# Two transformer layers: mixed attention, dense feed-forward, banded attention, routed experts

A Trainium2 kernel in Tile, and a series of changes to it. Each change is traced through the code, then its result is given.

The kernel keeps 256 tokens of width 1024 in `x` and runs two layers, the second ending in eight experts with two picks per token. Weights stream through a ring of raw buffers; the experts' gate and up products run on the Tensor engine into PSUM banks that `banks` hands out of `spin`, and the Scalar and Vector engines empty them. Each expert takes up to 64 tokens in a main path and up to 32 more in an overflow path under `arm`, a runtime test of the expert's count against `MAIN`; a later loop repeats the experts for counts above `CAP`. Expert results are spread back to token rows by matmuls with the transposed dispatch, held in views of a `room` tile. Waits follow the recorded tile accesses, and `in_order` adds compile-time edges that keep the issue order on the compute engines.

## The inputs

The reference program's inputs, by name, type and shape:

~~~text
x: float32 [1, 256, 1024]
positions: int32 [1, 256]
ev_attn_norm: float32 [1, 1024]
ev_w_in: float32 [1, 1024, 3072]
ev_q_norm: float32 [1, 64]
ev_k_norm: float32 [1, 64]
ev_lambda_q1: float32 [1, 64]
ev_lambda_k1: float32 [1, 64]
ev_lambda_q2: float32 [1, 64]
ev_lambda_k2: float32 [1, 64]
ev_subln: float32 [1, 128]
ev_w_out: float32 [1, 1024, 1024]
ev_ffn_norm: float32 [1, 1024]
ev_w_gate: float32 [1, 1024, 2816]
ev_w_up: float32 [1, 1024, 2816]
ev_w_down: float32 [1, 2816, 1024]
od_attn_norm: float32 [1, 1024]
od_w_qkv: float32 [1, 1024, 3072]
od_q_norm: float32 [1, 64]
od_k_norm: float32 [1, 64]
od_rel_bias: float32 [1, 16, 257]
od_w_out: float32 [1, 1024, 1024]
od_ffn_norm: float32 [1, 1024]
od_router: float32 [1, 1024, 8]
od_we_gate: float32 [1, 8, 1024, 3584]
od_we_up: float32 [1, 8, 1024, 3584]
od_we_down: float32 [1, 8, 3584, 1024]
~~~

## The kernel

This version passes the check below. Parts that the changes do not touch are left out, as marked.

~~~python
import math
from collections import deque
from contextlib import ExitStack, contextmanager
import concourse.bass as bass
import concourse.tile as tile
from concourse import mybir
from concourse._compat import with_exitstack
F32 = mybir.dt.float32
F32R = mybir.dt.float32r
BF = mybir.dt.bfloat16
I32 = mybir.dt.int32
U32 = mybir.dt.uint32
AF = mybir.ActivationFunctionType
OP = mybir.AluOpType
AX = mybir.AxisListType
EngineType = mybir.EngineType
P = 128
D = 1024
S = 256
T = S // P
KB = D // P
HD = 64
N_DF = 4
FFD = 2816
NE = 8
FFE = 3584
EPS = 1e-6
THETA = 500000.0
ROT = 16
NEG = -1.0e38
LAM_INIT = 0.8 - 0.6 * math.exp(-0.3 * 0)
REL_W = 384
SCALE = HD ** -0.5
C_GA0, C_GF0, C_GA1, C_GF1, C_HG, C_DG, C_FREQ, C_RG, C_LAM, C_SUB, C_END = 0, 8, 16, 24, 32, 34, 36, 44, 76, 332, 460
RAW_A, RAW_B, SPLIT = 7, 6, 5
MAIN, OV = 64, 32
GROUPS = P // OV
CAP = MAIN + OV
@with_exitstack
def kernel_body(ctx: ExitStack, tc: tile.TileContext, A: dict, out: bass.AP):
    nc = tc.nc
    consts = ctx.enter_context(tc.tile_pool(name="consts", bufs=1))
    raws = ctx.enter_context(tc.tile_pool(name="raws", bufs=RAW_A))
    wsp = ctx.enter_context(tc.tile_pool(name="wsp", bufs=SPLIT))
    sm = ctx.enter_context(tc.tile_pool(name="sm", bufs=2))
    wide = ctx.enter_context(tc.tile_pool(name="wide", bufs=1))
    psm = ctx.enter_context(tc.tile_pool(name="psm", bufs=2, space=bass.MemoryType.PSUM))
    def mm(o, lhsT, rhs, start, stop):
        nc.tensor.matmul(o, lhsT, rhs, start=start, stop=stop, skip_group_check=True)
    def act_set(name):
        return tc.keep_in_program_order(nc.scalar.preload_act_table_set(name)).ins
    def bank(tag):
        return psm.tile([P, 512], F32, name=tag)
    z_at = [0]
    def ztile():
        z_at[0] += 1
        return bank("za" if z_at[0] % 2 else "zb")
    ring = deque([(raws, "raw")] * RAW_A)
    once = set()
    def raw_tile():
        pool, tag = ring.popleft()
        if tag not in once:
            ring.append((pool, tag))
        return pool.tile([P, 4, 512], F32, name=tag)
    def split_tile():
        w = wsp.tile([P, 2, 2, 512], F32R, name="w")
        return w[:, 0], w[:, 1]
# ... lines 68 to 80 left out
    def load_rows(w, r0, nr, pieces=1):
        raw = []
        for k in range(0, nr, 2):
            r = raw_tile()
            s = 2 // pieces
            for i in range(0, 2, s):
                nc.sync.dma_start(r[:, 2 * i:2 * i + 2 * s].rearrange("p (f h) c -> p f (h c)", h=2),
                                  w[r0 + (k + i) * P:r0 + (k + i + s) * P, :].rearrange("(f p) c -> p f c", p=P))
            raw.append(r)
        return raw
    def load_halves(w, r0):
        raw = []
        for h in range(2):
            r = raw_tile()
            s = 2 - h
            for i in range(0, 4, s):
                nc.sync.dma_start(r[:, i:i + s], w[r0 + i * P:r0 + (i + s) * P, h * 512:(h + 1) * 512]
                                  .rearrange("(f p) c -> p f c", p=P))
            raw.append(r)
        return raw
    class Blocks:
        def __init__(self, raw):
            self.raw = raw
            self.parts = {}
        def ready(self, i, step=2):
            if i not in self.parts:
                r = self.raw[i // 2][:, 2 * (i % 2):2 * (i % 2) + 2]
                hi, lo = split_tile()
                for b in range(0, 2, step):
                    s = slice(b, b + step)
                    nc.scalar.activation(hi[:, s], r[:, s], AF.Copy)
                    nc.vector.tensor_tensor(lo[:, s], r[:, s], hi[:, s].bitcast(F32), op=OP.subtract)
                self.parts[i] = hi, lo
        def all(self):
            for i in range(2 * len(self.raw)):
                self.ready(i)
            return self
        def __getitem__(self, b):
            self.ready(b // 2)
            hi, lo = self.parts[b // 2]
            return hi[:, b % 2], lo[:, b % 2]
    class Feed:
        def __init__(self, loads):
            self.loads, self.raw, self.parts, self.at = iter(loads), [], [], 0
# ... lines 125 to 136 left out
        def take(self, ahead=SPLIT - 1):
            self.fill(self.at + ahead)
            self.at += 1
            return self.parts[self.at - 1]
    COMPUTE = (EngineType.PE, EngineType.Activation, EngineType.DVE)
    @contextmanager
    def in_order():
# ... lines 144 to 150 left out
        for i in traced[start:]:
            branch = "Conditional" in type(i).__name__
            for engine in COMPUTE if branch else (i.engine,):
                if engine not in COMPUTE:
                    continue
                if engine in last:
                    tc.add_manual_dep(i, last[engine], mybir.DependencyInfo(
                        mybir.DependencyClass.NoSync, mybir.DependencyReason.DATA), reason="in order")
                last[engine] = i.name
    def mm3(o, xx, wb, start, stop):
        (xh, xl), (wh, wl) = xx, wb
        mm(o, xh, wh, start, False)
        mm(o, xl, wh, False, False)
        mm(o, xh, wl, False, stop)
    w_in, w_out = A["ev_w_in"][0], A["ev_w_out"][0]
    x = consts.tile([P, T, D], F32, name="x")
    cst = consts.tile([P, C_LAM], F32, name="cst")
    posr = consts.tile([P, T], I32, name="posr")
# ... lines 169 to 172 left out
    def load_x(a, b):
        nc.sync.dma_start(x[:, :, a:b], A["x"][:, a:b].rearrange("(t p) c -> p t c", p=P))
    def load_first(a, b):
        nc.sync.dma_start(first[a // 4][:, a % 4:(b - 1) % 4 + 1],
                          w_in[a * P:b * P, 1536:2048].rearrange("(kb p) c -> p kb c", p=P))
# ... lines 178 to 185 left out
    wr16 = consts.tile([P, KB, 2 * NE], F32R, name="wr16")
    ident = consts.tile([P, P], F32, name="ident")
# ... lines 188 to 190 left out
    def rstd_of(ss, n, w, scale=1.0, name="ry"):
        a = sm.tile([P, T * 8], F32, name="ra")[:, :w]
        y = sm.tile([P, T * 8], F32, name=name)[:, :w]
        u = sm.tile([P, T * 8], F32, name="ru")[:, :w]
# ... lines 195 to 202 left out
    def split_from(hi, lo, src):
        nc.scalar.activation(hi, src, AF.Copy)
        nc.vector.tensor_tensor(lo, src, hi.bitcast(F32), op=OP.subtract)
    class Norm:
        def __init__(self, gcol):
            self.hT = [wide.tile([P, KB, S], F32R, name="hT" + s) for s in "hl"]
            self.ss = sm.tile([P, T, 2], F32, name="xss")
            self.gcol = gcol
        def turn(self, kbs):
            for k in kbs[::2]:
                pt = bank("tr").rearrange("p (b s) -> p b s", b=2)
                for b in range(2):
                    for t in range(T):
                        nc.tensor.transpose(pt[:, b, t * P:(t + 1) * P], x[:, t, (k + b) * P:(k + b + 1) * P], ident)
                g = [cst[:, self.gcol + k + b:self.gcol + k + b + 1] for b in range(2)]
                for b in range(2):
                    nc.scalar.activation(self.hT[0][:, k + b], pt[:, b], AF.Copy, scale=g[b])
                for b in range(2):
                    last = nc.vector.scalar_tensor_tensor(self.hT[1][:, k + b], pt[:, b], g[b],
                                                          self.hT[0][:, k + b].bitcast(F32), op0=OP.mult, op1=OP.subtract)
            return last.ins
        def squares(self, h, pool, tag, bufs=1):
            for t in range(T):
                sq = pool.tile([P, 512], F32, name="xsq", tag=tag, bufs=bufs)
                nc.scalar.activation(sq, x[:, t, h * 512:h * 512 + 512], AF.Square, accum_out=self.ss[:, t, h:h + 1])
        def rstd(self):
            ss = sm.tile([P, T], F32, name="xs")
            nc.vector.tensor_tensor(ss, self.ss[:, :, 0], self.ss[:, :, 1], op=OP.add)
            self.rx = rstd_of(ss, D, T, name="rx")
        def __getitem__(self, i):
            t, kb = i
            return self.hT[0][:, kb, t * P:(t + 1) * P], self.hT[1][:, kb, t * P:(t + 1) * P]
    def trans_split(src, nkb, parts):
        for kb in range(0, nkb, 2):
            pt = bank("tr").rearrange("p (b s) -> p b s", b=2)
            for b in range(2):
                for t in range(T):
                    nc.tensor.transpose(pt[:, b, t * P:(t + 1) * P], src[:, t, (kb + b) * P:(kb + b + 1) * P], ident)
            split_from(parts[0][:, kb:kb + 2], parts[1][:, kb:kb + 2], pt)
    def trans_keep(src, dst, scale):
        for b in range(0, 4, 2):
            pt = bank("tr").rearrange("p (b s) -> p b s", b=2)
            for i in range(2):
                for t in range(T):
                    nc.tensor.transpose(pt[:, i, t * P:(t + 1) * P], src[:, t, (b + i) * P:(b + i + 1) * P], ident)
            nc.scalar.activation(dst[:, b:b + 2, :], pt, AF.Copy, scale=scale)
    LOW, HIGH = range(0, KB // 2), range(KB // 2, KB)
# ... lines 250 to 259 left out
    def head_start(norm):
        return [(0, LOW), lambda: norm.turn(HIGH), (1, LOW), (0, HIGH), (1, HIGH)]
    def rows_half(acc, h, aT, wb, fs, start, stop):
        for i, (fa, fw) in enumerate(fs):
            for t in range(T):
                ts = slice(t * P, (t + 1) * P)
                mm3(acc[h][t], (aT[0][:, fa, ts], aT[1][:, fa, ts]), wb[2 * fw + h], start and i == 0,
                    stop and i == len(fs) - 1)
    def residual(acc, h):
        for t in range(T):
            s = slice(h * 512, h * 512 + 512)
            nc.vector.tensor_tensor(x[:, t, s], x[:, t, s], acc[h][t], op=OP.add)
# ... lines 272 to 282 left out
    SEG = ((0, P), (P, S))
    def oT_tiles():
        return [wide.tile([P, KB, S], F32R, name="oT" + s) for s in "hl"]
    def four(oT, i):
        return [o[:, 4 * i:4 * i + 4] for o in oT]
    oT = oT_tiles()
    with ExitStack() as ph:
        act = ph.enter_context(tc.tile_pool(name="act0", bufs=1, reuse_waits="tile"))
        norm = Norm(C_GA0)
        def consts_late():
            lv = late[:, 0:256].rearrange("p (a d) -> p a d", d=HD)
            lp = act.tile([P, 2, HD], F32, name="lp")
            ls = act.tile([P, 2], F32, name="ls")
# ... lines 296 to 299 left out
            nlam = act.tile([P, 1], F32, name="nlam")
            nc.vector.tensor_tensor(nlam, ls[:, 1:2], ls[:, 0:1], op=OP.subtract)
            nc.vector.tensor_scalar(nlam, nlam, -LAM_INIT, None, op0=OP.add)
            subg = act.tile([P, 2 * HD], F32, name="subg")
            nc.vector.tensor_scalar(subg, late[:, C_SUB - C_LAM:C_SUB - C_LAM + 2 * HD], 1.0 - LAM_INIT, None, op0=OP.mult)
            return nlam, subg
        def keep(o, dst):
            for t in range(T):
                nc.vector.tensor_scalar(dst[:, t], o[t], norm.rx[:, t:t + 1], None, op0=OP.mult)
        def head_squares(o):
            ss = sm.tile([P, T, 8], F32, name="hss")
            for t in range(T):
                sq = act.tile([P, 512], F32, name="hsq", tag="sq")
                nc.scalar.activation(sq, o[t], AF.Square, scale=norm.rx[:, t:t + 1])
                nc.vector.tensor_reduce(ss[:, t], sq.rearrange("p (h d) -> p h d", d=HD), axis=AX.X, op=OP.add)
            return ss.rearrange("p t h -> p (t h)")
        dq = act.tile([P, 2, T, 512], F32, name="dq", tag="n8")
        def diff_prep(o, m, r):
# ... lines 318 to 321 left out
            rp = act.tile([P, 4, T, 8, 8], F32, name="rp", tag="e", bufs=2)
# ... lines 323 to 331 left out
        dqT = act.tile([P, 4, S], F32, name="dqT")
        dkT = act.tile([P, 4, S], F32, name="dkT")
        qT = act.tile([P, 4, S], F32, name="qT")
        kT = act.tile([P, 4, S], F32, name="kT")
        def diff_scores(hh):
# ... lines 337 to 346 left out
            mx = sm.tile([P, 2, T], F32, name="mx", bufs=4)
            sums = sm.tile([P, 2, T], F32, name="sums", bufs=4)
            e = act.tile([P, 2, 384], F32, name="e", bufs=2)
# ... lines 350 to 366 left out
            wT = act.tile([P, 384], F32, name="dwT", tag="w384", bufs=9)
            nc.scalar.activation(wT, pt[:, :384], AF.Copy)
            return wT
        od = act.tile([P, T, 512], F32, name="od", tag="n4")
        oss = act.tile([P, T, N_DF], F32, name="oss")
        def diff_out(hh, wT):
# ... lines 373 to 378 left out
            for t in range(T):
                osq = act.tile([P, P], F32, name="osq", tag="sq")
                nc.scalar.activation(osq, ov[:, t * P:(t + 1) * P], AF.Square, accum_out=oss[:, t, hh:hh + 1])
        def diff_norm():
            r = rstd_of(oss.rearrange("p t h -> p (t h)"), P, T * N_DF).rearrange("p (t h) -> p t h", t=T)
            for t in range(T):
                for hh in range(N_DF):
                    c = slice(hh * P, hh * P + P)
                    nc.vector.scalar_tensor_tensor(od[:, t, c], od[:, t, c], r[:, t, hh:hh + 1], subg,
                                                   op0=OP.mult, op1=OP.mult)
        def stick_scores(h):
# ... lines 390 to 396 left out
            e = act.tile([P, 384], F32, name="se", bufs=2)
# ... lines 398 to 401 left out
            ee = act.tile([P, 2, 384], F32R, name="see", bufs=2)
# ... lines 403 to 406 left out
            w = act.tile([P, 384], F32, name="sw", tag="w384", bufs=9)
            nc.scalar.activation(w, zv, AF.Exp)
            return w
        def stick_out(hp, ws):
            ov = bank("tr")
            for kb, (a, b) in enumerate(((0, S), (S, 384))):
                for j in range(2):
                    c = slice((2 * hp + j) * HD, (2 * hp + j + 1) * HD)
                    mm(ov[j * HD:(j + 1) * HD, kb * P:S], vs[:, kb, c], ws[j][:, a:b], kb == 0, kb == 1)
            split_from(oT[0][:, hp], oT[1][:, hp], ov[:, :S])
        with in_order():
            wb = Blocks(first)
            warm = act.tile([P, 512], BF, name="warm", tag="sq")
# ... lines 420 to 435 left out
        cmask = act.tile([P, 64], BF, name="cmask")
        nc.vector.memset(cmask, 0.0)
        nc.vector.memset(cmask[0:64], NEG)
        smask = act.tile([P, P], BF, name="smask")
# ... lines 440 to 442 left out
        part = act.tile([P, 2, P], F32, name="part")
# ... lines 444 to 446 left out
        both = act.tile([P, 2, P], F32R, name="both")
        nc.gpsimd.tensor_copy(both, part)
        suf, negones = both[:, 0], both[:, 1]
        identb = act.tile([P, P], BF, name="identb")
        nc.gpsimd.tensor_copy(identb, ident)
        late = act.tile([P, C_END - C_LAM], F32, name="late")
        nc.sync.dma_start(late, A["small"][:, C_LAM:])
        with tc.issue_after(turned[0]):
            posf = act.tile([P, T], F32, name="posf")
            nc.vector.tensor_copy(posf, posr)
            ang = act.tile([P, T, 8], F32, name="ang")
# ... lines 458 to 462 left out
            for nm, sh in (("cos", 0.25), ("sin", 0.0)):
                kf = act.tile([P, T, 8], F32, name="kf")
                ki = act.tile([P, T, 8], I32, name="ki")
                r = act.tile([P, T, 8], F32, name="rr")
# ... lines 467 to 474 left out
                cs[nm] = act.tile([P, T, 8], F32, name=nm)
                tc.keep_in_program_order(nc.scalar.activation(cs[nm], r, AF.Sin))
        logs = act_set("natural_log_exp_and_others")
        rot = act.tile([P, 2, 4, T, 8], F32, name="rot")
# ... lines 479 to 482 left out
        dg = act.tile([P, 2], F32, name="dg")
# ... lines 484 to 494 left out
        qn = act.tile([P, T, 512], F32, name="qn", tag="n4")
# ... lines 496 to 500 left out
        kn = act.tile([P, T, 512], F32, name="kn", tag="n4")
# ... lines 502 to 507 left out
        vv = act.tile([P, 2, T, 512], F32, name="vv", tag="n8")
# ... lines 509 to 526 left out
    with ExitStack() as ph:
        act = ph.enter_context(tc.tile_pool(name="act1", bufs=1, reuse_waits="tile"))
# ... lines 529 to 531 left out
        def gate_up(c0, n, plan=None):
            a = act.tile([P, T, 512], F32, name="a", bufs=2)
# ... lines 534 to 550 left out
            aT = [act.tile([P, 4, S], F32R, name="aT" + s, bufs=2) for s in "hl"]
# ... lines 552 to 566 left out
    with ExitStack() as ph:
        act = ph.enter_context(tc.tile_pool(name="act2", bufs=1, reuse_waits="tile"))
        hg = act.tile([P, 2], F32, name="hg")
# ... lines 570 to 572 left out
        wr = act.tile([P, KB, NE], F32, name="wr")
        nc.scalar.dma_start(wr, A["router"])
        split_from(wr16[:, :, 0:NE], wr16[:, :, NE:], wr)
        def band_scores(pr, qT, kT, rq):
            hp = pr % 4
            rb = act.tile([P, 2, S], F32, name="rb", bufs=2)
# ... lines 579 to 588 left out
            e = act.tile([P, 2, 384], F32, name="e", bufs=2)
            mx = sm.tile([P, 2, T], F32, name="mx", bufs=4)
            sums = sm.tile([P, 2, T], F32, name="sums", bufs=4)
            eTs = []
            for j in range(2):
# ... lines 594 to 606 left out
                eT = act.tile([P, 384], F32, name="eT", bufs=8)
# ... lines 608 to 610 left out
        def band_out(pr, eTs, v):
            hp = pr % 4
            ov = bank("tr")
            cs = [slice((2 * hp + j) * HD, (2 * hp + j + 1) * HD) for j in range(2)]
            for j in range(2):
                mm(ov[j * HD:(j + 1) * HD, 0:S], v[:, 0, cs[j]], eTs[j][:, 0:S], True, False)
            for j in range(2):
                mm(ov[j * HD:(j + 1) * HD, P:S], v[:, 1, cs[j]], eTs[j][:, S:384], False, True)
            split_from(oT[0][:, pr], oT[1][:, pr], ov[:, :S])
        QT, KT, RQ, V, E = {}, {}, {}, {}, {}
        def qk(half, plan=None):
            n8 = act.tile([P, 2, T, 512], F32, name="qkn", tag="n8")
            QT[half] = act.tile([P, 4, S], F32, name="qT")
            KT[half] = act.tile([P, 4, S], F32, name="kT")
# ... lines 625 to 635 left out
            nc.vector.tensor_tensor(k4, k4, r.rearrange("p (t h) -> p t h", t=T)[:, :, :, None]
                                    .to_broadcast([P, T, 8, HD]), op=OP.mult)
            def turn():
                trans_keep(n8[:, 1], KT[half], hg[:, 1:2])
            return turn
        def vv(half):
            V[half] = act.tile([P, T, 512], F32, name="v")
            keep(products(norm, Blocks(load_cols([(w_qkv, 2 * D + half * 512, 512)]))), V[half])
        def scores(prs):
            for pr in prs:
                E[pr] = band_scores(pr, QT[pr // 4], KT[pr // 4], RQ[pr // 4])
# ... lines 647 to 662 left out
    def rows_all(acc, aT, wb, nf, start):
        for f in range(nf):
            for h in range(2):
                rows_half(acc, h, aT, wb, [(f, f)], start and f == 0, False)
# ... lines 667 to 669 left out
        def __init__(self, e, c0, n, i):
            self.e, self.c0, self.n, self.i = e, c0, n, i
            self.last = c0 + n == FFE
# ... lines 673 to 683 left out
    def piece():
        return raw_tile().rearrange("p a b -> p (a b)")
    def cols_piece(w, c0, n, k):
        nk = max(1, 2048 // n)
        def load():
            r = piece()[:, 0:nk * n].rearrange("p (k c) -> p k c", c=n)
            nc.sync.dma_start(r, w[k * P:(k + nk) * P, c0:c0 + n].rearrange("(kb p) c -> p kb c", p=P))
            return r
        return load
    def rows_piece(w, r0):
        def load():
            r = piece().rearrange("p (j c) -> p j c", j=2)
            nc.sync.dma_start(r, w[r0:r0 + 2 * P, :].rearrange("(p j) c -> p j c", j=2))
            return r
        return load
    def pieces_of():
        def downs(q):
            for r in range(q.c0, q.c0 + q.n, 2 * P):
                yield rows_piece(ed[q.e], r)
        for q, before in zip(chunks, [None] + chunks):
            for w in (eg[q.e], eu[q.e]):
                for k in range(0, KB, max(1, 2048 // q.n)):
                    yield cols_piece(w, q.c0, q.n, k)
            if before:
                yield from downs(before)
        yield from downs(chunks[-1])
    class Pieces:
        def __init__(self, loads, skip=0):
            self.loads, self.tiles = iter(loads), deque()
            for _ in range(skip):
                next(self.loads)
        def more(self, n):
            for _ in range(n):
                load = next(self.loads, None)
                if load:
                    self.tiles.append(load())
        def take(self, n):
            return [self.tiles.popleft() for _ in range(n)]
    with ExitStack() as ph:
        act = ph.enter_context(tc.tile_pool(name="act3", bufs=1, reuse_waits="tile"))
        rawb = ph.enter_context(tc.tile_pool(name="rawb", bufs=RAW_B, reuse_waits="tile"))
        iota8 = act.tile([P, 8], F32, name="iota8")
        nc.gpsimd.iota(iota8, pattern=[[1, 8]], base=0, channel_multiplier=0, allow_small_or_imprecise_dtypes=True)
        slots = act.tile([P, CAP], F32, name="slots")
        nc.gpsimd.iota(slots, pattern=[[1, CAP]], base=0, channel_multiplier=0, allow_small_or_imprecise_dtypes=True)
        both = act.tile([P, 2, P], BF, name="both", tag="disp", bufs=2)
        tri, ones = both[:, 0], both[:, 1]
        nc.gpsimd.memset(tri, 1.0)
        nc.gpsimd.affine_select(tri, tri, pattern=[[1, P]], compare_op=OP.is_gt, fill=0.0, base=0,
                                channel_multiplier=-1)
        nc.gpsimd.memset(ones, 1.0)
        quarter = act.tile([P, 2], F32, name="quarter")
        nc.gpsimd.memset(quarter, 0.0)
        for k in range(GROUPS):
            nc.gpsimd.memset(quarter[k * OV:(k + 1) * OV, k % 2:k % 2 + 1], 1.0)
        comb = act.tile([P, T, NE], F32, name="comb")
        sel = act.tile([P, T, NE], F32, name="sel")
        selx = act.tile([P, T, NE], F32, name="selx")
        pos = act.tile([P, T, NE], F32, name="pos")
        count = act.tile([P, NE], I32, name="count")
        most = act.tile([P, 1], I32, name="most")
        aos = act.tile([P, 512], F32, name="aos")
        def dispatch(e):
            dt = act.tile([P, T, CAP], F32, name="disp", bufs=2)
            dx = act.tile([P, T, CAP], F32, name="dispx")
            for o, value in ((dx, selx), (dt, sel)):
                for t in range(T):
                    nc.vector.tensor_scalar(o[:, t], slots, pos[:, t, e:e + 1], value[:, t, e:e + 1], op0=OP.is_equal,
                                            op1=OP.mult)
            return dt, dx
        class Rows:
            def __init__(self, e, room):
                self.dt, self.dx = dispatch(e)
                self.xg = room
            def gather(self, kbs):
                o = banks(1)[0].rearrange("p (b s) -> p b s", b=4)
                for b, kb in enumerate(kbs):
                    for t in range(T):
                        mm(o[:, b, 0:CAP], x[:, t, kb * P:(kb + 1) * P], self.dx[:, t], t == 0, t == T - 1)
                k = kbs[0]
                nc.vector.tensor_tensor(self.xg[:, k:k + 4], o[:, :, 0:CAP],
                                        cst[:, C_GF1 + k:C_GF1 + k + 4, None].to_broadcast([P, 4, CAP]), op=OP.mult)
        def rows_in(tiles):
            return [r[:, i] for r in tiles for i in range(r.shape[1])]
        def parts(n):
            h = n // 2
            return [(b, min(512, h - b)) for b in range(0, h, 512)]
        def groups(n):
            w = max(256, n // GROUPS // 256 * 256 + (256 if n // GROUPS % 256 else 0))
            return n // w, w
        def main_cols(o, rows, tiles, n, kb0):
            for b, (c, w) in zip(o, parts(n)):
                for kb, r in enumerate(rows_in(tiles), kb0):
                    for k in range(2):
                        at = k * n // 2 + c
                        mm(b[k * MAIN:(k + 1) * MAIN, 0:w], rows.xg[:, kb, 0:MAIN], r[:, at:at + w],
                           kb == 0, kb == KB - 1)
        def over_cols(o, rows, tiles, n, kb0):
            g, w = groups(n)
            for kb, r in enumerate(rows_in(tiles), kb0):
                for k in range(g):
                    mm(o[k * OV:(k + 1) * OV, 0:w], rows.xg[:, kb, MAIN:CAP], r[:, k * w:(k + 1) * w],
                       kb == 0, kb == KB - 1)
        def turn(a, np, w, dst, m):
            for b in range(0, w, 512):
                pt = banks(1)[0]
                n = min(512, w - b)
                for i in range(n // P):
                    c, j = b + i // 2 * 256, i % 2
                    nc.tensor.transpose(pt[:, i * P:i * P + np], a[0:np, c + j:c + 2 * P:2], ident[0:np, 0:np])
                nc.scalar.activation(dst[:, b:b + n].rearrange("p (i s) -> p i s", s=P)[:, :, 0:np],
                                     pt[:, 0:n].rearrange("p (i s) -> p i s", s=P)[:, :, 0:np], AF.Copy)
        def blocks(i0, tiles, w, m):
            found = []
            for i, r in enumerate(tiles, i0):
                for j in range(2):
                    found.append((2 * i + j, r[:, j], (i % (w // 256) * 2 + j) * P + i // (w // 256) * m))
            return found
        def main_down(y, aT, i0, tiles, n, start, stop):
            for f, r, at in blocks(i0, tiles, n // 2, MAIN):
                for k in range(2):
                    mm(y[k * MAIN:(k + 1) * MAIN], aT[:, at:at + MAIN], r[:, k * 512:(k + 1) * 512],
                       start and f == 0, stop and f == n // P - 1)
        def over_down(y, aT, i0, tiles, n, start, stop):
            for f, r, at in blocks(i0, tiles, groups(n)[1], OV):
                for k in range(GROUPS):
                    mm(y[k * OV:(k + 1) * OV, 0:256], aT[:, at:at + OV], r[:, k * 256:(k + 1) * 256],
                       start and f == 0, stop and f == n // P - 1)
        def sums():
            yx = act.tile([P, T, D], F32, name="yx")
            for t in range(T):
                nc.scalar.activation(yx[:, t], x[:, t], AF.Copy)
            room = wide.tile([P, 2, 1024], F32R, name="oTl")
            return (yx, room[:, 0].rearrange("p (i c) -> p i c", i=2),
                    room[:, 1, 0:2 * T * P].rearrange("p (e t s) -> p e t s", e=2, t=T),
                    room[:, 1, 2 * T * P:4 * T * P].rearrange("p (r t s) -> p r t s", r=2, t=T))
        class Expert:
            def __init__(self, e, rv):
                self.e, self.rv = e, rv
                self.y, self.yo = ys[e % 2], yos[e % 2]
            def room(self):
                self.rows = Rows(self.e, rooms[self.e % 2])
            def turned(self, o, n, ss):
                for t in range(T):
                    for k in range(0, P, n):
                        mm(o[k:k + n, t], self.rows.dt[:, t, ss], ident, True, True)
            def turn(self):
                self.dT = total[2][:, self.e % 2]
                pt = banks(1)[0][:, 0:T * P].rearrange("p (t s) -> p t s", t=T)
                self.turned(pt, MAIN, slice(0, MAIN))
                nc.scalar.activation(self.dT, pt, AF.Copy)
            def turn_over(self):
                pt = banks(1)[0][:, 0:T * P].rearrange("p (t s) -> p t s", t=T)
                with arm(self.rv):
                    self.turned(pt, OV, slice(MAIN, CAP))
                    for r in range(2):
                        nc.scalar.activation(total[3][:, r], pt, AF.Copy, scale=quarter[:, r:r + 1])
            def add_to(self, t, h, o):
                s = slice(h * 512, h * 512 + 512)
                yx = total[0][:, t, s]
                nc.vector.scalar_tensor_tensor(yx, o, comb[:, t, self.e:self.e + 1], yx, op0=OP.mult, op1=OP.add)
            def split(self):
                split_from(total[1][:, 0], total[1][:, 1], self.y)
            def split_over(self, yy):
                split_from(yy[:, 0], yy[:, 1], self.yo[:, 0:256])
            def main_sums(self, os, t, stop):
                for i in range(2):
                    for k in range(2):
                        ps = slice(k * MAIN, (k + 1) * MAIN)
                        mm(os[k], self.dT[ps, t], total[1][ps, i], i == 0, stop and i == 1)
            def over_sums(self, os, yy, start):
                for t in range(T):
                    for r in range(2):
                        for i in range(2):
                            for h in range(2):
                                ps = slice(h * P // 2, (h + 1) * P // 2)
                                mm(os[t][h][:, r * 256:(r + 1) * 256], total[3][ps, r, t], yy[ps, i], start and i == 0,
                                   i == 1)
            def add(self, t):
                os = banks(2)
                self.main_sums(os, t, True)
                for k in range(2):
                    self.add_to(t, k, os[k])
            def add_over(self, yy):
                self.split_over(yy)
                os = [banks(2) for _ in range(T)]
                self.over_sums(os, yy, True)
                for t in range(T):
                    for h in range(2):
                        self.add_to(t, h, os[t][h])
            def finish(self, over):
                yy = split_room()
                self.split()
                with arm(self.rv):
                    over()
                    self.split_over(yy)
                os = [banks(2) for _ in range(T)]
                for t in range(T):
                    self.main_sums(os[t], t, self.rv is not None)
                with arm(self.rv):
                    self.over_sums(os, yy, False)
                for t in range(T):
                    for k in range(2):
# ... lines 887 to 889 left out
        def split_room():
            pool, tag = ring[0]
            ring.rotate(-1)
            return pool.tile([P, 2, 2, 512], F32R, name=tag)[:, 0, :, 0:256]
        @contextmanager
        def arm(rv):
            if rv is None:
                yield
                return
            with tc.If(rv > MAIN):
                with in_order():
                    yield
        total = []
        at = [0]
        def spans(n):
            return [(i, min(4, n - i)) for i in range(0, n, 4)]
        def banks(n, use=True):
            found = [spin[(at[0] + i) % len(spin)] for i in range(n)]
            at[0] += n * use
            return found
        def activate(a, os, n, us=None):
            for o, (c, w) in zip(os, parts(n)):
                if us:
                    nc.vector.tensor_tensor(a[:, c:c + w], o[:, 0:w], a[:, c:c + w], op=OP.mult)
                else:
                    nc.scalar.activation(a[:, c:c + w], o[:, 0:w], AF.Silu)
        def experts(rows, feed, first, rvs):
            found = [Expert(e, rvs[e] if rvs else None) for e in range(NE)]
            found[0].rows = rows
            ao, turned, ready = aos, [], []
            def turn_main(i):
                turn(turned.pop(), P, chunks[i].n // 2, aTs[0][i % 2], MAIN)
            def turn_over(i):
                g, w = groups(chunks[i].n)
                turn(ao, g * OV, w, aTs[1][i % 2], OV)
            def down(i, turns=None):
                q = chunks[i]
                x, cuts = found[q.e], spans(q.n // 256)
                for p, (i0, m) in enumerate(cuts):
                    dn = feed.take(m)
                    final = q.last and p == len(cuts) - 1
                    main_down(x.y, aTs[0][i % 2], i0, dn, q.n, q.i == 0, q.last)
                    def over():
                        over_down(x.yo, aTs[1][i % 2], i0, dn, q.n, q.i == 0, q.last)
                    if turns and not p:
                        turn_main(turns)
                    if final and i == len(chunks) - 1:
                        x.finish(over)
                        return
                    if final:
                        x.split()
                        yy = act.tile([P, 2, 512], F32R, name="a")[:, :, 0:256]
                    same = turns and not p and chunks[turns].e == q.e
                    with arm(x.rv):
                        over()
                        if same:
                            turn_over(turns)
                        if final:
                            x.add_over(yy)
                    if turns and not p and not same:
                        with arm(found[chunks[turns].e].rv):
                            turn_over(turns)
                    feed.more(m)
                if q.last:
                    ready.append(x)
            def cols(x, main, over, n, mid=None, end=None):
                cuts = spans(KB // max(1, 2048 // n))
                nk = max(1, 2048 // n)
                for p, (i0, m) in enumerate(cuts):
                    tiles = feed.take(m)
                    main_cols(main, x.rows, tiles, n, i0 * nk)
                    if mid and not p:
                        mid[0]()
                        with arm(mid[1]):
                            mid[2]()
                    if p == len(cuts) - 1:
                        end[0]()
                    with arm(x.rv):
                        over_cols(over, x.rows, tiles, n, i0 * nk)
                        if p == len(cuts) - 1:
                            end[1]()
                    feed.more(m)
            for i, q in enumerate(chunks):
                x, n = found[q.e], q.n
                done = first and not i
                before = ready.pop() if ready else None
                m = len(parts(n))
                og, ow = groups(n)
                part = ao[0:og * OV, 0:ow]
                def gate():
                    turned.insert(0, act.tile([P, 1024], F32, name="a"))
                    activate(turned[0], g, n)
                if done:
                    turned.append(act.tile([P, 1024], F32, name="a"))
                else:
                    g = banks(m)
                    go = banks(1)[0]
                    mid = (lambda: turn_main(0), found[0].rv, lambda: turn_over(0)) if i == 1 else None
                    cols(x, g, go, n, mid, (gate, lambda: nc.scalar.activation(part, go[0:og * OV, 0:ow], AF.Silu)))
                if before:
                    before.add(0)
                def up():
                    a = turned[0]
                    if done:
                        g = banks(1)
                        first(g[0], 0)
                        nc.scalar.activation(a[:, 0:n // 2], g[0][:, 0:n // 2], AF.Copy)
                    activate(a, u, n, True)
                def up_over():
                    if done:
                        go = banks(1)[0]
                        first(go, 1)
                        nc.scalar.activation(part, go[0:og * OV, 0:ow], AF.Copy)
                    nc.vector.tensor_tensor(part, uo[0:og * OV, 0:ow], part, op=OP.mult)
                u = banks(m)
                uo = banks(1)[0]
                cols(x, u, uo, n, None, (up, up_over))
                if before:
                    before.add(1)
                if q.last:
                    if not total:
                        total.extend(sums())
                    x.turn()
                to = chunks[i + 1] if i + 1 < len(chunks) else None
                nxt = found[to.e] if to and to.i == 0 else None
                if nxt:
                    nxt.room()
                if i:
                    down(i - 1, i)
                if q.last:
                    x.turn_over()
                if nxt:
                    nxt.rows.gather(range(0, 4))
                    nxt.rows.gather(range(4, 8))
            down(len(chunks) - 1)
        def loads():
            yield lambda: load_rows(w_out, 512, 4), 2
            end = [ring.pop() for _ in range(2)]
            ring.extend([(rawb, "rawb")] * RAW_B)
            ring.extend(end)
            yield lambda: load_cols([(eg[0], 0, 512)]), 2
        feed = Feed(loads())
        rooms = []
# ... lines 1033 to 1035 left out
        def out_rows(h, f):
            for t in range(T):
                ts = slice(t * P, (t + 1) * P)
                mm3(acc[h][t], (aT[0][:, f, ts], aT[1][:, f, ts]), w2[f][h], False, f == 3)
        w2 = []
# ... lines 1041 to 1059 left out
        pz = psm.tile([2 * NE, S], F32, name="zb")
        def logits(kbs):
            for j in range(2):
                for kb in kbs:
                    mm(pz, wr16[:, kb], norm.hT[j][:, kb], kb == 0 and j == 0, kb == KB - 1 and j == 1)
        g = [bank("mm") for _ in range(T)]
        wg = []
        def gate(t, p):
            if len(wg) <= p:
                wg.append(feed.take(0))
            for i in range(2):
                kb = 2 * p + i
                mm3(g[t], norm[t, kb], wg[p][i], kb == 0, kb == KB - 1)
# ... lines 1073 to 1079 left out
        zT = act.tile([P, 512], F32, name="a")[0:2 * NE, 0:S]
# ... lines 1081 to 1087 left out
        m8 = act.tile([P, T, 8], F32, name="m8")
        i8 = act.tile([P, T, 8], U32, name="i8")
        if8 = act.tile([P, T, 8], F32, name="if8")
# ... lines 1091 to 1095 left out
        oh = act.tile([P, T, 2, 8], F32, name="oh")
# ... lines 1097 to 1099 left out
        selb = act.tile([P, T, NE], BF, name="selb")
        nc.vector.tensor_tensor(selb, oh[:, :, 0], oh[:, :, 1], op=OP.add)
        nc.vector.tensor_tensor(sel, oh[:, :, 0], oh[:, :, 1], op=OP.add)
        gt = act.tile([P, T, 4], F32, name="gt")
# ... lines 1104 to 1116 left out
        st = wide.tile([P, 2, 1024], F32, name="oTh")
# ... lines 1118 to 1121 left out
        mo = act.tile([P, 1], F32, name="mo")
        nc.vector.tensor_reduce(mo, pp[:, T], axis=AX.X, op=OP.max)
        nc.vector.tensor_copy(most, mo)
        for t in range(T):
            nc.scalar.activation(gt[:, t, 1:2], gt[:, t, 0:1], AF.Exp, scale=norm.rx[:, t:t + 1])
        act_set("silu_and_others")
        sh = st[:, 0].rearrange("p (t c) -> p t c", t=T)
        nc.scalar.activation(sh[:, 0], g[0], AF.Silu, scale=norm.rx[:, 0:1])
        gate(1, 3)
        rows.gather(range(0, 4))
        nc.scalar.activation(sh[:, 1], g[1], AF.Silu, scale=norm.rx[:, 1:2])
        rows.gather(range(4, 8))
        nc.vector.tensor_scalar(gt[:, :, 2:3], gt[:, :, 1:2], 1.0, None, op0=OP.add)
        nc.vector.reciprocal(gt[:, :, 2:3], gt[:, :, 2:3])
# ... lines 1136 to 1139 left out
        st2 = wide.tile([P, 2, 1024], F32, name="hTh")
        aTs = [[st2[:, i] for i in range(2)], [sh[:, i] for i in range(2)]]
        rooms.append(act.tile([P, KB, CAP], F32, name="xg"))
        spin.extend(bank("mm") for _ in range(2))
# ... lines 1144 to 1147 left out
        ring.extendleft(reversed(later))
        pieces.more(len(later))
        def first(o, g):
            w, n, ss = (OV, groups(512)[0], slice(MAIN, CAP)) if g else (MAIN, 2, slice(0, MAIN))
            h = 512 // n
            for t in range(T):
                for k in range(n):
                    mm(o[k * w:(k + 1) * w, 0:h], rows0.dt[:, t, ss], sh[:, t, k * h:(k + 1) * h],
                       t == 0, t == T - 1)
        rows0 = rows
        rvs = [nc.values_load(count[0:1, e:e + 1], min_val=0, max_val=S) for e in range(NE)]
        experts(rows, pieces, first, rvs)
        flow.close()
        rv = nc.values_load(most[0:1, 0:1], min_val=0, max_val=S)
        for done in range(CAP, S, CAP):
            with tc.If(rv > done):
                nc.vector.tensor_scalar(pos, pos, -float(CAP), None, op0=OP.add)
                with in_order():
                    rows = Rows(0, rooms[0])
                    rows.gather(range(0, 4))
                    rows.gather(range(4, 8))
                    pieces = Pieces(pieces_of())
                    pieces.more(len(ring))
                    experts(rows, pieces, None, None)
_BIG = ("ev_w_in", "ev_w_out", "ev_w_gate", "ev_w_up", "ev_w_down", "od_w_qkv", "od_w_out",
        "od_we_gate", "od_we_up", "od_we_down")
def kernel(**inputs):
    import numpy as np
    import concourse.bacc as _bacc
    import concourse.tile as _tile
# ... lines 1178 to 1185 left out
    def every(row):
        return np.broadcast_to(row, (P, row.shape[0]))
    freq = np.power(THETA, -np.arange(0, ROT, 2) / ROT).astype(np.float32)
    arrays["small"] = np.ascontiguousarray(np.concatenate(
        [one[n].reshape(KB, P).T for n in ("ev_attn_norm", "ev_ffn_norm", "od_attn_norm", "od_ffn_norm")]
        + [np.tile(one[n], 2)[:, None] for n in ("od_q_norm", "od_k_norm")]
        + [np.tile(np.concatenate([np.ones(ROT, np.float32), one[n][ROT:]]), 2)[:, None]
# ... lines 1193 to 1197 left out
    for n, a in arrays.items():
        args[n] = nc.dram_tensor("in_" + n, a.shape, mybir.dt.from_np(a.dtype), kind="ExternalInput").ap()
    out = nc.dram_tensor("out_0", (S, D), F32, kind="ExternalOutput").ap()
# ... lines 1201 to 1205 left out
~~~

## The check

Each version is built for the chip and then run in the instruction-level simulator with its race detector on. The run must end, and the outputs must be finite and agree with the reference within bounds. A version can fail by a data race (a PSUM bank conflict among them), a semaphore race, a deadlock, NaN or inf, wrong values, a read of memory that it has not written, or a refusal by the build. The simulator fills memory that was never written with NaN and refuses most reads of bytes that still belong to an earlier tile. Tile gives a tile its slot at its first write; tiles of one tag take their slots in the order in which the code first writes them, while other ready work may be reordered; a deadlock over slots is found when the kernel is built.

## Change 1, to the kernel above

~~~diff
--- before.py
+++ after.py
@@ -960,14 +960,15 @@
                     main_cols(main, x.rows, tiles, n, i0 * nk)
                     if mid and not p:
                         mid[0]()
-                        with arm(mid[1]):
-                            mid[2]()
                     if p == len(cuts) - 1:
                         end[0]()
                     with arm(x.rv):
                         over_cols(over, x.rows, tiles, n, i0 * nk)
                         if p == len(cuts) - 1:
                             end[1]()
+                    if mid and not p:
+                        with arm(mid[1]):
+                            mid[2]()
                     feed.more(m)
             for i, q in enumerate(chunks):
                 x, n = found[q.e], q.n
@@ -1016,8 +1017,6 @@
                     nxt.room()
                 if i:
                     down(i - 1, i)
-                if q.last:
-                    x.turn_over()
                 if nxt:
                     nxt.rows.gather(range(0, 4))
                     nxt.rows.gather(range(4, 8))
~~~

The change moves the armed mid[2]() call in cols to after over_cols and end[1](), and removes the x.turn_over() call after down. Two things are to be checked: whether ao still holds chunk 0's values when mid[2]() runs, and whether total[3] holds the current expert's turned overflow dispatch whenever over_sums reads it.

In the chunk loop `ao` is written through `part`, by the `end[1]()` of the gate and up calls of `cols`. `mid` is set only for `i == 1`, and `mid[2]()` runs at `not p`. With `n` above 1024, `spans` gives two cuts and `end[1]()` falls in the second; with one cut it comes first. Either way `turn_over(0)` is armed by `found[0].rv`, the condition under which chunk 0's `up_over` filled `part`, so it reads written bytes.

`total[3]` is `room[:, 1, 512:1024]` of a new `oTl` tile in `wide`, whose single slot held the attention's `oTl`. `turn` fills `total[2]` and `split` fills `total[1]`; the only writer of `total[3]` is the activation in the method `Expert.turn_over`, which nothing calls any more.

256 tokens with two picks each give 512 picks over 8 experts, so unless every count is exactly 64, some `rv > MAIN` holds. For that expert `add_over` or `finish` reaches `over_sums`, whose matmuls read `total[3][ps, r, t]`. Those are elements 1536 to 2047 per partition, bytes that still belong to the earlier `oTl`.

Verdict: it reads memory that it has not written, or goes out of bounds.

Result: the version read memory that it had not written, or went out of bounds.

~~~text
RuntimeError: Attempt to read data for sbuf tensor oTl_4731 (id: 558) accessed memory that's potentially conflicting with
  - oTl_2580 (line 285, id: 304)
~~~

## Change 2, to the kernel above

~~~diff
--- before.py
+++ after.py
@@ -732,10 +732,6 @@
         nc.gpsimd.affine_select(tri, tri, pattern=[[1, P]], compare_op=OP.is_gt, fill=0.0, base=0,
                                 channel_multiplier=-1)
         nc.gpsimd.memset(ones, 1.0)
-        quarter = act.tile([P, 2], F32, name="quarter")
-        nc.gpsimd.memset(quarter, 0.0)
-        for k in range(GROUPS):
-            nc.gpsimd.memset(quarter[k * OV:(k + 1) * OV, k % 2:k % 2 + 1], 1.0)
         comb = act.tile([P, T, NE], F32, name="comb")
         sel = act.tile([P, T, NE], F32, name="sel")
         selx = act.tile([P, T, NE], F32, name="selx")
@@ -815,29 +811,21 @@
                 nc.scalar.activation(yx[:, t], x[:, t], AF.Copy)
             room = wide.tile([P, 2, 1024], F32R, name="oTl")
             return (yx, room[:, 0].rearrange("p (i c) -> p i c", i=2),
-                    room[:, 1, 0:2 * T * P].rearrange("p (e t s) -> p e t s", e=2, t=T),
-                    room[:, 1, 2 * T * P:4 * T * P].rearrange("p (r t s) -> p r t s", r=2, t=T))
+                    room[:, 1].rearrange("p (e g t s) -> p e g t s", e=2, g=2, t=T))
         class Expert:
             def __init__(self, e, rv):
                 self.e, self.rv = e, rv
                 self.y, self.yo = ys[e % 2], yos[e % 2]
             def room(self):
                 self.rows = Rows(self.e, rooms[self.e % 2])
-            def turned(self, o, n, ss):
-                for t in range(T):
-                    for k in range(0, P, n):
-                        mm(o[k:k + n, t], self.rows.dt[:, t, ss], ident, True, True)
             def turn(self):
                 self.dT = total[2][:, self.e % 2]
-                pt = banks(1)[0][:, 0:T * P].rearrange("p (t s) -> p t s", t=T)
-                self.turned(pt, MAIN, slice(0, MAIN))
+                pt = banks(1)[0].rearrange("p (g t s) -> p g t s", g=2, t=T)
+                for g, (n, ss) in enumerate(((MAIN, slice(0, MAIN)), (OV, slice(MAIN, CAP)))):
+                    for t in range(T):
+                        for k in range(0, P, n):
+                            mm(pt[k:k + n, g, t], self.rows.dt[:, t, ss], ident, True, True)
                 nc.scalar.activation(self.dT, pt, AF.Copy)
-            def turn_over(self):
-                pt = banks(1)[0][:, 0:T * P].rearrange("p (t s) -> p t s", t=T)
-                with arm(self.rv):
-                    self.turned(pt, OV, slice(MAIN, CAP))
-                    for r in range(2):
-                        nc.scalar.activation(total[3][:, r], pt, AF.Copy, scale=quarter[:, r:r + 1])
             def add_to(self, t, h, o):
                 s = slice(h * 512, h * 512 + 512)
                 yx = total[0][:, t, s]
@@ -850,14 +838,15 @@
                 for i in range(2):
                     for k in range(2):
                         ps = slice(k * MAIN, (k + 1) * MAIN)
-                        mm(os[k], self.dT[ps, t], total[1][ps, i], i == 0, stop and i == 1)
+                        mm(os[k], self.dT[ps, 0, t], total[1][ps, i], i == 0, stop and i == 1)
             def over_sums(self, os, yy, start):
-                for t in range(T):
-                    for r in range(2):
+                for q in range(2):
+                    for t in range(T):
                         for i in range(2):
                             for h in range(2):
-                                ps = slice(h * P // 2, (h + 1) * P // 2)
-                                mm(os[t][h][:, r * 256:(r + 1) * 256], total[3][ps, r, t], yy[ps, i], start and i == 0,
+                                k = 2 * h + q
+                                ps = slice(k * OV, (k + 1) * OV)
+                                mm(os[t][h][:, q * 256:(q + 1) * 256], self.dT[ps, 1, t], yy[ps, i], start and i == 0,
                                    i == 1)
             def add(self, t):
                 os = banks(2)
@@ -960,14 +949,15 @@
                     main_cols(main, x.rows, tiles, n, i0 * nk)
                     if mid and not p:
                         mid[0]()
-                        with arm(mid[1]):
-                            mid[2]()
                     if p == len(cuts) - 1:
                         end[0]()
                     with arm(x.rv):
                         over_cols(over, x.rows, tiles, n, i0 * nk)
                         if p == len(cuts) - 1:
                             end[1]()
+                    if mid and not p:
+                        with arm(mid[1]):
+                            mid[2]()
                     feed.more(m)
             for i, q in enumerate(chunks):
                 x, n = found[q.e], q.n
@@ -1016,8 +1006,6 @@
                     nxt.room()
                 if i:
                     down(i - 1, i)
-                if q.last:
-                    x.turn_over()
                 if nxt:
                     nxt.rows.gather(range(0, 4))
                     nxt.rows.gather(range(4, 8))
~~~

The change drops quarter and turn_over, has turn put main and overflow dispatch into self.dT together, makes over_sums use 32-partition slices, and moves mid[2]() after over_cols. Two things are to be checked: whether over_sums pairs each slice of self.dT and yy with its columns of os without clearing an unfinished sum, and whether ao still holds chunk 0's values when mid[2]() runs.

`over_down` leaves output columns 256k to 256k + 255 on partitions 32k to 32k + 31, and `turn` repeats the overflow dispatch on all four such groups. With `k = 2 * h + q`, that is half `q` of `os[t][h]`, so the pairing is right. The q = 1 `start` is issued after the q = 0 sum of that bank has had both its `i` matmuls, so no partial sum is cleared.

Each `ps` is now 32 partitions, one row tile. Into `os[0][0]`, q = 0 contracts from partition 0 and q = 1 from partition 32, six matmuls after the last of q = 0, with only matmuls between them, none of which waits for that one. The Trainium skill's TensorE page has different row tiles running concurrently, and its PSUM page forbids two of them in one bank and quadrant without synchronisation. 512 picks over 8 experts arm this code unless every count is exactly 64.

`ao` keeps chunk 0's values if chunk 1 has two cuts, since `end[1]()` then falls in the second. That bears on values only; the two unordered writes of one bank are met during the run.

Verdict: it fails with a data race.

Result: the version failed with a data race.

~~~text
PsumBankConflict: PSUM bank conflict (core 0): PE WRITE(tr_3904) and the earlier PE WRITE(tr_3904) both use PSUM bank 3, partitions 0-31, and nothing orders them: the earlier instruction is PE instruction #2883 and engine PE is only synchronized with PE instructions through #2880. PSUM collision: two Tensor Engine matmuls from different row tiles (stationary operands at SBUF partitions 0 and 32, tiling mode 32x128) write the same PSUM bank quadrant (partitions 0-127 and 0-127) without ordering. The PE array runs different row tiles of one tiling mode concurrently; on trn2 this is NRT error 1004 (PSUM_COLLISION) at 4 or more fp32 columns per matmul and silently wrong sums at 1-2 columns. Order the two with a semaphore wait, or put them on different banks. (neuron-cc's scheduler fences such pairs, in a pass concourse does not run; Tile serializes the accesses to each PSUM bank.)
[cut]
~~~

## Change 3, to the kernel above

~~~diff
--- before.py
+++ after.py
@@ -815,29 +815,21 @@
                 nc.scalar.activation(yx[:, t], x[:, t], AF.Copy)
             room = wide.tile([P, 2, 1024], F32R, name="oTl")
             return (yx, room[:, 0].rearrange("p (i c) -> p i c", i=2),
-                    room[:, 1, 0:2 * T * P].rearrange("p (e t s) -> p e t s", e=2, t=T),
-                    room[:, 1, 2 * T * P:4 * T * P].rearrange("p (r t s) -> p r t s", r=2, t=T))
+                    room[:, 1].rearrange("p (e g t s) -> p e g t s", e=2, g=2, t=T))
         class Expert:
             def __init__(self, e, rv):
                 self.e, self.rv = e, rv
                 self.y, self.yo = ys[e % 2], yos[e % 2]
             def room(self):
                 self.rows = Rows(self.e, rooms[self.e % 2])
-            def turned(self, o, n, ss):
-                for t in range(T):
-                    for k in range(0, P, n):
-                        mm(o[k:k + n, t], self.rows.dt[:, t, ss], ident, True, True)
             def turn(self):
                 self.dT = total[2][:, self.e % 2]
-                pt = banks(1)[0][:, 0:T * P].rearrange("p (t s) -> p t s", t=T)
-                self.turned(pt, MAIN, slice(0, MAIN))
+                pt = banks(1)[0].rearrange("p (g t s) -> p g t s", g=2, t=T)
+                for g, (n, ss) in enumerate(((MAIN, slice(0, MAIN)), (OV, slice(MAIN, CAP)))):
+                    for t in range(T):
+                        for k in range(0, P, n):
+                            mm(pt[k:k + n, g, t], self.rows.dt[:, t, ss], ident, True, True)
                 nc.scalar.activation(self.dT, pt, AF.Copy)
-            def turn_over(self):
-                pt = banks(1)[0][:, 0:T * P].rearrange("p (t s) -> p t s", t=T)
-                with arm(self.rv):
-                    self.turned(pt, OV, slice(MAIN, CAP))
-                    for r in range(2):
-                        nc.scalar.activation(total[3][:, r], pt, AF.Copy, scale=quarter[:, r:r + 1])
             def add_to(self, t, h, o):
                 s = slice(h * 512, h * 512 + 512)
                 yx = total[0][:, t, s]
@@ -850,14 +842,15 @@
                 for i in range(2):
                     for k in range(2):
                         ps = slice(k * MAIN, (k + 1) * MAIN)
-                        mm(os[k], self.dT[ps, t], total[1][ps, i], i == 0, stop and i == 1)
+                        mm(os[k], self.dT[ps, 0, t], total[1][ps, i], i == 0, stop and i == 1)
             def over_sums(self, os, yy, start):
-                for t in range(T):
-                    for r in range(2):
+                for q in range(2):
+                    for t in range(T):
                         for i in range(2):
                             for h in range(2):
-                                ps = slice(h * P // 2, (h + 1) * P // 2)
-                                mm(os[t][h][:, r * 256:(r + 1) * 256], total[3][ps, r, t], yy[ps, i], start and i == 0,
+                                k = 2 * h + q
+                                ps = slice(k * OV, (k + 1) * OV)
+                                mm(os[t][h][:, q * 256:(q + 1) * 256], self.dT[ps, 1, t], yy[ps, i], start and i == 0,
                                    i == 1)
             def add(self, t):
                 os = banks(2)
@@ -960,14 +953,15 @@
                     main_cols(main, x.rows, tiles, n, i0 * nk)
                     if mid and not p:
                         mid[0]()
-                        with arm(mid[1]):
-                            mid[2]()
                     if p == len(cuts) - 1:
                         end[0]()
                     with arm(x.rv):
                         over_cols(over, x.rows, tiles, n, i0 * nk)
                         if p == len(cuts) - 1:
                             end[1]()
+                    if mid and not p:
+                        with arm(mid[1]):
+                            mid[2]()
                     feed.more(m)
             for i, q in enumerate(chunks):
                 x, n = found[q.e], q.n
@@ -1016,8 +1010,6 @@
                     nxt.room()
                 if i:
                     down(i - 1, i)
-                if q.last:
-                    x.turn_over()
                 if nxt:
                     nxt.rows.gather(range(0, 4))
                     nxt.rows.gather(range(4, 8))
~~~

The change has turn put main and overflow dispatch into self.dT, removes turn_over while quarter stays allocated, makes over_sums use 32-partition slices, and moves mid[2]() after over_cols. Two things are to be checked: whether ao still holds chunk 0's values when mid[2]() runs, and whether over_sums pairs each slice of self.dT and yy with its columns of os without clearing an unfinished sum.

`mid[2]()` now follows `over_cols` and stays under `not p`, while `end[1]()`, which rewrites `ao` through `part`, needs `p == len(cuts) - 1`. A chunk 1 wider than 1024 columns has two cuts, so there `ao` is rewritten one trip later. The order could only change values, and only for expert 0. `quarter` is still filled but has no reader.

In `over_sums`, `k = 2 * h + q` takes partitions 32k to 32k + 31 of `self.dT[ps, 1, t]` and `yy`, and writes columns `q * 256` on of `os[t][h]`, which match `over_down`'s group k. All eight q = 0 matmuls precede the first of q = 1, so each `start` meets finished sums.

The row tiles do not hold. Bank `os[t][0]` gets q = 0 from partition 0 and q = 1 from partition 32; bank `os[t][1]` gets 64 and 96. Only matmuls on other banks lie between the two, and none waits for the first. The Trainium skill's PSUM page says that different row tiles of one tiling mode writing one bank and quadrant collide unless software orders them. Any count above 64, which 512 picks over 8 experts force unless all are equal, runs this unordered pair.

Verdict: it fails with a data race.

Result: the version failed with a data race.

~~~text
PsumBankConflict: PSUM bank conflict (core 0): PE WRITE(tr_3910) and the earlier PE WRITE(tr_3910) both use PSUM bank 3, partitions 0-31, and nothing orders them: the earlier instruction is PE instruction #2883 and engine PE is only synchronized with PE instructions through #2880. PSUM collision: two Tensor Engine matmuls from different row tiles (stationary operands at SBUF partitions 0 and 32, tiling mode 32x128) write the same PSUM bank quadrant (partitions 0-127 and 0-127) without ordering. The PE array runs different row tiles of one tiling mode concurrently; on trn2 this is NRT error 1004 (PSUM_COLLISION) at 4 or more fp32 columns per matmul and silently wrong sums at 1-2 columns. Order the two with a semaphore wait, or put them on different banks. (neuron-cc's scheduler fences such pairs, in a pass concourse does not run; Tile serializes the accesses to each PSUM bank.)
[cut]
~~~
